# A change to a kernel

A Trainium2 kernel in Tile. Each change is traced through the code before it is run; then its result is given, and at the end why.

## The inputs

From the reference program:

~~~python
D_MODEL = 1024
BATCH = 1
SEQ = 1024
DEPTH = 1
CHUNK = 64
N_MEM = 256
N_MIXERS = 3
MIXER_W = D_MODEL
GDN_DK = 128
GDN_DV = 128
GDN_HEADS = MIXER_W // GDN_DV
GDN_KW = GDN_HEADS * GDN_DK
GDN_VW = GDN_HEADS * GDN_DV
GDN_QKV = 2 * GDN_KW + GDN_VW
CONV_K = 4
ML_DQK = 64
ML_DV = 128
ML_HEADS = MIXER_W // ML_DV
ML_KW = ML_HEADS * ML_DQK
ML_VW = ML_HEADS * ML_DV
SB_DH = 64
SB_HEADS = MIXER_W // SB_DH
SB_W = SB_HEADS * SB_DH
SB_BLOCK = 128
MEM_HEADS = 4
MEM_DH = 128
MEM_W = MEM_HEADS * MEM_DH
MIX_W = MIXER_W + MEM_W
GDN_IN = GDN_QKV + GDN_VW + 2 * GDN_HEADS + MEM_W
ML_IN = 2 * ML_KW + 2 * ML_VW + 2 * ML_HEADS + MEM_W
SB_IN = 3 * SB_W + MEM_W
D_FF = -(-8 * D_MODEL // (3 * 256)) * 256
N_GDN = (DEPTH + 2) // N_MIXERS
N_ML = (DEPTH + 1) // N_MIXERS
N_SB = DEPTH // N_MIXERS
EPS = 1e-6
kernel_name = "hybrid_gdn_mlstm_stickbreak_mem_trunk"
_drawn_inputs = setup_inputs
def setup_inputs(seed: int = 0) -> dict:
    key = jax.random.key(seed)
    ks = jax.random.split(key, 24)
    dt = jnp.exp(jax.random.uniform(ks[14], (N_GDN, GDN_HEADS), jnp.float32,
                                    minval=math.log(1e-3), maxval=math.log(1e-1)))
    return {
        "x": jax.random.normal(ks[0], (BATCH, SEQ, D_MODEL), jnp.float32),
        "mem": jax.random.normal(ks[1], (BATCH, N_MEM, D_MODEL), jnp.float32),
        "mem_norm": _gain(ks[2], (D_MODEL,)),
        "norm_pre_mix": _gain(ks[3], (DEPTH, D_MODEL)),
        "norm_post_mix": _gain(ks[4], (DEPTH, D_MODEL)),
        "norm_pre_ffn": _gain(ks[5], (DEPTH, D_MODEL)),
        "norm_post_ffn": _gain(ks[6], (DEPTH, D_MODEL)),
        "w_mem_kv": _w(ks[7], (DEPTH, D_MODEL, 2 * MEM_W), D_MODEL),
        "w_out": _w(ks[8], (DEPTH, MIX_W, D_MODEL), MIX_W),
        "w_ffn_in": _w(ks[9], (DEPTH, D_MODEL, 2 * D_FF), D_MODEL),
        "w_ffn_out": _w(ks[10], (DEPTH, D_FF, D_MODEL), D_FF),
        "gdn_w_in": _w(ks[11], (N_GDN, D_MODEL, GDN_IN), D_MODEL),
        "gdn_conv": _w(ks[12], (N_GDN, CONV_K, GDN_QKV), CONV_K),
        "gdn_a_log": jnp.log(jax.random.uniform(ks[13], (N_GDN, GDN_HEADS), jnp.float32, minval=1.0, maxval=16.0)),
        "gdn_dt_bias": dt + jnp.log(-jnp.expm1(-dt)),
        "gdn_out_norm": _gain(ks[15], (N_GDN, GDN_DV)),
        "ml_w_in": _w(ks[16], (N_ML, D_MODEL, ML_IN), D_MODEL),
        "ml_i_bias": 0.1 * jax.random.normal(ks[17], (N_ML, ML_HEADS), jnp.float32),
        "ml_f_bias": jax.random.uniform(ks[18], (N_ML, ML_HEADS), jnp.float32, minval=3.0, maxval=6.0),
        "ml_out_norm": _gain(ks[19], (N_ML, ML_DV)),
        "sb_w_in": _w(ks[20], (N_SB, D_MODEL, SB_IN), D_MODEL),
    }
def setup_inputs(seed=0):
    import zlib
    import numpy as np
    out = dict(_drawn_inputs(seed))
    spreads = {}
    factors = {'mem_norm': 8.0,
     'norm_post_mix': 3.5,
     'norm_pre_ffn': 3.261,
     'norm_post_ffn': 16.415,
     'gdn_out_norm': 20.37}
    for name, (base, spread) in spreads.items():
        noise = np.random.default_rng([zlib.crc32(name.encode()), seed]).standard_normal(out[name].shape)
        drawn = base * np.exp(spread * noise) if base else spread * noise
        out[name] = __import__('jax').numpy.asarray(drawn.astype(out[name].dtype))
    for name, factor in factors.items():
        out[name] = (out[name] * factor).astype(out[name].dtype)
    return out
~~~

## The kernel

This version passes the check below. Parts that the changes do not touch are left out, as marked.

~~~python
from contextlib import ExitStack
import numpy as np
import concourse.bass as bass
import concourse.tile as tile
from concourse import mybir
from concourse._compat import with_exitstack
F32 = mybir.dt.float32
F32R = mybir.dt.float32r
F16 = mybir.dt.float16
AF = mybir.ActivationFunctionType
ALU = mybir.AluOpType
AX = mybir.AxisListType
P = 128
S = 1024
D = 1024
NT = S // P
ND = D // P
H = 8
MH = 4
NM = 256
DFF = 2816
NF = DFF // P
HF = 512
EPS = 1e-6
# ... lines 25 to 31 stand in the diff
    nc = tc.nc
    PS = bass.MemoryType.PSUM
    const = ctx.enter_context(tc.tile_pool(name="const", bufs=1))
    ps = ctx.enter_context(tc.tile_pool(name="ps", bufs=1, space=PS))
    wp = ctx.enter_context(tc.tile_pool(name="wp", bufs=2))
    dram = ctx.enter_context(tc.tile_pool(name="dram", bufs=1, space=bass.MemoryType.DRAM))
    grow_d = dram.tile([H * NT, P], F32, name="grow_d")
    y_d = [dram.tile([P, S], F32, name=f"y_d{i}") for i in range(H + MH)]
    km_d = [dram.tile([P, NM], F32, name=f"km_d{i}") for i in range(MH)]
    vm_d = [dram.tile([P, HF], F32, name=f"vm_d{i}") for i in range(2)]
    h_d = [dram.tile([P, D], F32, name=f"h_d{i}") for i in range(NT)]
    def load_const(src, shape, dt, name):
        t = const.tile(shape, dt, name=name)
        nc.sync.dma_start(t, src)
        return t
    ident = load_const(a["ident"], [P, P], F32, "ident_sb")
    gcol = load_const(a["gcols"], [P, 3, ND], F32, "gcols_sb")
    epsc = const.tile([P, 8], F32, name="epsc")
# ... lines 50 to 56 stand in the diff
    small = ctx.enter_context(tc.tile_pool(name="small", bufs=2))
    def split(raw, shape, hitag, lotag, hb=None, lb=None, lo_eng=None):
        hi = wp.tile(shape, F32R, tag=hitag, name=hitag, bufs=hb)
        lo = wp.tile(shape, F32R, tag=lotag, name=lotag, bufs=lb)
        nc.scalar.copy(hi, raw)
        (lo_eng or nc.gpsimd).tensor_tensor(out=lo, in0=raw, in1=hi.bitcast(F32), op=ALU.subtract)
        return hi, lo
    def load_split(src, shape=(P, ND, P), zero_cols=None):
        raw = wp.tile(list(shape), F32, tag="raw", name="raw", bufs=2)
        if zero_cols is not None:
            nc.gpsimd.memset(raw, 0.0)
            nc.sync.dma_start(raw[:, :, :zero_cols], src)
        else:
            nc.sync.dma_start(raw, src)
        return split(raw, list(shape), "whi", "wlo", hb=3, lb=3)
    specs = [("ab", a["w_ab"])] + [("t", a["w_k"][i]) for i in range(MH)] + [("v", a["w_v"][i]) for i in range(ND // 2)]
    for h in range(H):
# ... lines 74 to 80 stand in the diff
    def next_w(idx=[0]):
        while len(wq) < min(idx[0] + 1 + AHEAD, len(specs)):
            kind, src = specs[len(wq)]
            wq.append(load_split(src, shape={"v": (P, 2, HF), "r": (P, D)}.get(kind, (P, ND, P)),
                                 zero_cols=16 if kind == "ab" else None))
        idx[0] += 1
        return wq[idx[0] - 1]
    def mm3(ps, whi, wlo, uhi, ulo, first, last):
        nc.tensor.matmul(ps, whi, uhi, start=first, stop=False)
# ... lines 90 to 107 stand in the diff
            w = nt * P
            nc.scalar.activation(hi_of(dt), pt[:, :w], AF.Copy, scale=g)
            nc.vector.scalar_tensor_tensor(out=lo_of(dt), in0=pt[:, :w], scalar=g,
                                           in1=hi_of(dt).bitcast(F32),
                                           op0=ALU.mult, op1=ALU.subtract)
    def rms_rows(src_tile, xn):
        junk = xp.tile([P, D], F32, tag="xj", name="xj")
        ss = small.tile([P, 1], F32, tag="ss", name="ss", bufs=6)
        nc.scalar.activation(junk, src_tile, AF.Square, accum_out=ss)
        rs = small.tile([P, 1], F32, tag="rstd", name="rstd", bufs=6)
        rstd_into(rs, ss, 1.0 / D, 1)
        nc.vector.tensor_scalar(out=xn, in0=src_tile, scalar1=rs, scalar2=None, op0=ALU.mult)
    for hf in range(2):
        xs = []
        for n in range(4):
            t = xp.tile([P, D], F32, tag="xin", name="xin", bufs=8)
            nc.sync.dma_start(t, a["x"][(hf * 4 + n) * P:(hf * 4 + n + 1) * P, :])
            rms_rows(t, t)
            xs.append(t)
        norm_transpose(xs, 0, lambda dt: uhi[hf][:, dt, :], lambda dt: ulo[hf][:, dt, :], 4)
    tri = load_const(a["tri"], [P, P], F32, "tri_sb")
    ident16 = load_const(a["ident16"], [P, P], F16, "ident16_sb")
    lvmask = load_const(a["lvmask"], [P, len(LEVELS), 64], F16, "lvmask_sb")
    mu = load_const(a["mu"], [P, P], F16, "mu_sb")
    convw = load_const(a["convw"], [P, 24, 4], F32, "convw_sb")
    onorm = load_const(a["onorm"], [P, 1], F32, "onorm_sb")
    alog = load_const(a["alog"].broadcast_to([P, H]), [P, H], F32, "alog_sb")
    dtb = load_const(a["dtb"].broadcast_to([P, H]), [P, H], F32, "dtb_sb")
    ones = const.tile([P, P], F32, name="ones_sb")
    nc.gpsimd.memset(ones, 1.0)
# ... lines 138 to 144 stand in the diff
            yield hf, pj
# ... lines 146 to 152 stand in the diff
    nc.vector.tensor_copy(ab, pab[:, :16 * NT].rearrange("p (n c) -> p c n", c=16))
    a_in = ab[:, 0:H, :]
    b_in = ab[:, H:2 * H, :]
    shp = [P, H, NT]
    def ct(name):
        return const.tile(shp, F32, name=name)
    def tmp(name):
        return xp.tile(shp, F32, tag=name, name=name, bufs=1)
    beta, neg_eg, eg_last, eg_tot, gc = ct("beta"), ct("neg_eg"), ct("eg_last"), ct("eg_tot"), ct("gc")
    t1 = tmp("t1")
    nc.scalar.activation(t1, b_in, AF.Exp, scale=-1.0)
    nc.vector.tensor_scalar(out=t1, in0=t1, scalar1=1.0, scalar2=None, op0=ALU.add)
    nc.vector.reciprocal(beta, t1)
# ... lines 166 to 169 left out
    nc.vector.scalar_tensor_tensor(out=na, in0=mx, scalar=-2.0, in1=adt, op0=ALU.mult, op1=ALU.add)
    nc.scalar.activation(e1, na, AF.Exp)
# ... lines 172 to 175 left out
    nc.vector.reciprocal(r1, d1)
    nc.vector.tensor_scalar(out=l1, in0=l1, scalar1=tiny, scalar2=None, op0=ALU.add)
    nc.vector.tensor_tensor(out=l1, in0=l1, in1=r1, op=ALU.mult)
    nc.vector.tensor_tensor(out=l1, in0=l1, in1=e1, op=ALU.mult)
    nc.vector.tensor_tensor(out=sp, in0=l1, in1=mx, op=ALU.add)
    ea = tmp("ea")
    nc.scalar.activation(ea[:, :, 0], alog, AF.Exp)
    nc.vector.tensor_scalar(out=ea[:, :, 1], in0=ea[:, :, 0], scalar1=-1.0, scalar2=None, op0=ALU.mult)
# ... lines 184 to 190 stand in the diff
    eg = tmp("eg")
    nc.scalar.activation(eg, gc, AF.Exp)
    nc.vector.tensor_scalar(out=neg_eg, in0=eg, scalar1=-1.0, scalar2=None, op0=ALU.mult)
    nc.scalar.activation(eg_tot.rearrange("p h n -> p (h n)"), pg[:, 64:128], AF.Exp)
    dl = tmp("dl")
# ... lines 196 to 202 stand in the diff
    nc.sync.dma_start(grow_d, grt)
    mp = xp
    mhi = mp.tile([P, ND, NM], F32R, name="mhi", bufs=1)
    mlo = mp.tile([P, ND, NM], F32R, name="mlo", bufs=1)
    ms = []
    for n in range(2):
        t = mp.tile([P, D], F32, tag="xin", name="min", bufs=8)
        nc.sync.dma_start(t, a["mem"][n * P:(n + 1) * P, :])
        rms_rows(t, t)
        ms.append(t)
# ... lines 213 to 225 stand in the diff
            dt = d2 * 2 + k
            for m in range(2):
                mh_ = mhi[:, dt, m * P:(m + 1) * P]
                ml_ = mlo[:, dt, m * P:(m + 1) * P]
                nc.tensor.matmul(pvm[m], mh_, whi[:, k, :], start=(dt == 0), stop=False)
                nc.tensor.matmul(pvm[m], mh_, wlo[:, k, :], start=False, stop=False)
                nc.tensor.matmul(pvm[m], ml_, whi[:, k, :], start=False, stop=(dt == ND - 1))
    for m in range(2):
        vm = mp.tile([P, HF], F32, tag="vm", name="vm")
        nc.vector.tensor_copy(vm, pvm[m])
        nc.sync.dma_start(vm_d[m], vm)
    s0.close()
    hp = s1.enter_context(tc.tile_pool(name="hp", bufs=1, side="right", reuse_waits="tile"))
    s1p = ExitStack()
    pp = s1p.enter_context(tc.tile_pool(name="pp", bufs=2, side="right", reuse_waits="tile"))
    C4 = 4
# ... lines 242 to 246 left out
    def u4(tag, bufs, dt=F32, name=None):
        return hp.tile([P, C4, P], dt, tag=tag, name=name or tag, bufs=bufs)
    def flat(t):
        return t.rearrange("p n c -> p (n c)")
    def b3(t):
        return t.rearrange("p (n c) -> p n c", c=P)
    def bc(col):
        return col.unsqueeze(2).broadcast_to([P, C4, P])
    def conv_silu(ct_i):
        cb = pp.tile([P, S + 4], F32, tag="cb", name="cb")
        nc.gpsimd.memset(cb[:, 0:4], 0.0)
        for hf, pj in proj():
            nc.scalar.copy(cb[:, 4 + hf * HF:4 + (hf + 1) * HF], pj)
        cv = pp.tile([P, NT, P], F32, tag="cv", name="cv", bufs=4)
        cf = flat(cv)
        w = convw[:, ct_i, :]
        nc.vector.tensor_scalar(out=cf, in0=cb[:, 4:], scalar1=w[:, 3:4], scalar2=None, op0=ALU.mult)
        for j in (2, 1, 0):
            nc.vector.scalar_tensor_tensor(out=cf, in0=cb[:, 1 + j:1 + j + S], scalar=w[:, j:j + 1],
                                           in1=cf, op0=ALU.mult, op1=ALU.add)
# ... lines 267 to 273 stand in the diff
    def sumsq(pt):
        ss = small.tile([P, C4], F32, tag="ss8", name="ss8", bufs=4)
        junk = u4("sq", 2, name="junk")
        for n in range(C4):
            nc.scalar.activation(junk[:, n, :], pt[:, n * P:(n + 1) * P], AF.Square, accum_out=ss[:, n:n + 1])
        return ss
    def p_k(h, st):
        st["kT"] = conv_silu(8 + h)
    def p_vq(h, st):
        st["vT"] = conv_silu(16 + h)
        st["qT"] = conv_silu(h)
    def p_z(h, st):
        zs = pp.tile([P, S], F32, tag="zs", name="zs")
# ... lines 287 to 299 stand in the diff
        kg = u4("kg", 3)
        nc.gpsimd.tensor_tensor(out=kg, in0=kh, in1=bc(eg_last[:, h, n0:n0 + C4]), op=ALU.mult)
        gr = u4("gr", 3)
        nc.sync.dma_start(flat(gr), grow_d[h * NT + n0:h * NT + n0 + C4, :].rearrange("n i -> (n i)")
                          .unsqueeze(0).broadcast_to([P, HF]))
        E = u4("E", 3)
        nc.gpsimd.tensor_tensor(out=E, in0=gr, in1=bc(gc[:, h, n0:n0 + C4]), op=ALU.subtract)
        nc.gpsimd.affine_select(out=E, in_=E, pattern=[[0, C4], [1, P]], compare_op=ALU.is_ge,
                                fill=-30000.0, base=0, channel_multiplier=-1)
# ... lines 309 to 315 stand in the diff
            nc.vector.scalar_tensor_tensor(out=at[:, n, :], in0=pkk[:, n * P:(n + 1) * P],
                                           scalar=beta[:, h, n0 + n:n0 + n + 1], in1=E[:, n, :],
                                           op0=ALU.mult, op1=ALU.mult)
        nc.gpsimd.affine_select(out=at, in_=at, pattern=[[0, C4], [1, P]], compare_op=ALU.not_equal,
                                fill=1.0, base=0, channel_multiplier=-1)
        ah = u4("ah", 2, F16)
        al = u4("al", 2, F16)
        nc.scalar.copy(flat(ah), flat(at))
        nc.gpsimd.tensor_tensor(out=flat(al), in0=flat(at), in1=flat(ah), op=ALU.subtract)
        st.update(khT=khT, kg=kg, gr=gr, E=E, ah=ah, al=al)
    def inverse(h, hf, hd, st):
        ah, al = st["ah"], st["al"]
# ... lines 328 to 334 stand in the diff
        for i, b in enumerate(LEVELS):
            def half(t, k):
# ... lines 337 to 343 stand in the diff
                out=Z.rearrange("p n (m two b) -> p n m two b", two=2, b=b)[:, :, :, 0, :],
                in0=pz[:, :C4 * 64].rearrange("p (n m b) -> p n m b", n=C4, b=b),
# ... lines 346 to 355 stand in the diff
                                    in1=half(T, 0), op=ALU.add)
# ... lines 357 to 374 stand in the diff
        st["uf"] = uf
    def vq(h, hf, hd, st):
        n0 = hf * C4
        pvt = transposes(hd["vT"][:, n0:n0 + C4, :], "pvt")
        vt = u4("vt", 2)
        nc.scalar.copy(flat(vt), pvt)
        qT = hd["qT"][:, n0:n0 + C4, :]
        pq = transposes(qT, "pq")
# ... lines 383 to 389 stand in the diff
        nc.gpsimd.tensor_tensor(out=gr, in0=qT, in1=gr, op=ALU.mult)
# ... lines 391 to 401 stand in the diff
                nc.tensor.matmul(pc[:, 0:P], khT[:, c, :], S0, start=True, stop=True)
                r = small.tile([P, P], F32, tag="r", name="r")
                nc.vector.scalar_tensor_tensor(out=r, in0=pc[:, 0:P], scalar=neg_eg[:, h, n:n + 1],
                                               in1=vt[:, c, :], op0=ALU.mult, op1=ALU.add)
            nc.tensor.matmul(pc[:, P:2 * P], uf[:, c, :], r, start=True, stop=True)
            vn = small.tile([P, P], F32, tag="vn", name="vn")
            nc.vector.tensor_scalar(out=vn, in0=pc[:, P:2 * P], scalar1=beta[:, h, n:n + 1],
                                    scalar2=None, op0=ALU.mult)
            if n < NT - 1:
                nc.tensor.matmul(pc[:, 2 * P:3 * P], kg[:, c, :], vn, start=True, stop=True)
                sn = small.tile([P, P], F32, tag="st", name="st", bufs=3)
                if n == 0:
                    nc.vector.tensor_copy(sn, pc[:, 2 * P:3 * P])
                else:
                    nc.vector.scalar_tensor_tensor(out=sn, in0=S0, scalar=eg_tot[:, h, n:n + 1],
                                                   in1=pc[:, 2 * P:3 * P], op0=ALU.mult, op1=ALU.add)
# ... lines 418 to 426 left out
    def post(h, hf, hd, st):
        rq, oss, os_ = st["rq"], st["oss"], st["os"]
        rq2 = small.tile([P, C4], F32, tag="rq2", name="rq2")
        nc.gpsimd.tensor_tensor(out=rq2, in0=rq, in1=rq, op=ALU.mult)
        nc.gpsimd.tensor_tensor(out=rq2, in0=rq2, in1=oss, op=ALU.mult)
        sc = small.tile([P, C4], F32, tag="sc", name="sc")
        rstd_into(sc, rq2, 1.0 / (128.0 * 128.0), C4)
        nc.gpsimd.tensor_tensor(out=sc, in0=sc, in1=rq, op=ALU.mult)
        nc.gpsimd.tensor_scalar(out=sc, in0=sc, scalar1=128.0 ** -0.5, scalar2=1.0, op0=ALU.mult, op1=ALU.mult)
        nc.gpsimd.tensor_tensor(out=os_, in0=os_, in1=bc(sc), op=ALU.mult)
        pyt = transposes(os_, "pyt")
        y = hd["zs"][:, hf * HF:(hf + 1) * HF]
        nc.vector.scalar_tensor_tensor(out=y, in0=pyt, scalar=onorm, in1=y, op0=ALU.mult, op1=ALU.mult)
        nc.sync.dma_start(y_d[h][:, hf * HF:(hf + 1) * HF], y)
    hd = [{} for _ in range(H)]
    st = [{} for _ in range(2 * H)]
    def stage(fn, u):
# ... lines 444 to 555 stand in the diff
        rstd_into(rs, ss, 1.0 / D, 1)
        return rs
    def post_mix(hf, acc):
# ... lines 559 to 568 stand in the diff
            nc.gpsimd.tensor_tensor(out=ss, in0=ss2[:, 0:1], in1=ss2[:, 1:2], op=ALU.add)
            rs = rstd1(ss)
            for d in range(2):
                ds_ = slice(d * HF, (d + 1) * HF)
                nc.vector.scalar_tensor_tensor(out=ht[:, ds_], in0=acc[n][d], scalar=rs, in1=grow[0][:, ds_],
                                               op0=ALU.mult, op1=ALU.mult)
# ... lines 575 to 592 stand in the diff
            ws[k] = (next_w(), next_w())
# ... lines 594 to 601 stand in the diff
                    dt == 0, dt == ND - 1)
        sg = gp.tile([P, HF], F32, tag="sg", name="sg")
        nc.scalar.activation(sg, pg, AF.Silu)
        nc.vector.tensor_tensor(out=sg, in0=pu, in1=sg, op=ALU.mult)
# ... lines 606 to 617 stand in the diff
        for k in range(k0, k1):
            for hf in range(2):
                if (k, hf) not in done:
                    ffn_in(k, hf)
        for k in range(k0, k1):
            raw = wp.tile([P, D], F32, tag="raw", name="raw")
            nc.sync.dma_start(raw, a["w_ffn_out"][k * P:(k + 1) * P, :])
            wh = fp.tile([P, D], F32R, tag="woh", name="woh", bufs=3)
            wl = fp.tile([P, D], F32R, tag="wol", name="wol", bufs=3)
            nc.scalar.copy(wh, raw)
            nc.gpsimd.tensor_tensor(out=wl, in0=raw, in1=wh.bitcast(F32), op=ALU.subtract)
            wos[k] = (wh, wl)
# ... lines 630 to 636 stand in the diff
                    gh, gl = gts[k]
                    wh, wl = wos[k]
                    nc.tensor.matmul(acc[d], gh[:, ts_], wh[:, ds_], start=(k == k0), stop=False)
                    nc.tensor.matmul(acc[d], gh[:, ts_], wl[:, ds_], start=False, stop=False)
                    nc.tensor.matmul(acc[d], gl[:, ts_], wh[:, ds_], start=False, stop=(k == k1 - 1))
            for d in range(2):
                ds_ = slice(d * HF, (d + 1) * HF)
                if gi == 0:
                    nc.vector.tensor_copy(facc[n][:, ds_], acc[d])
                else:
                    nc.vector.tensor_tensor(out=facc[n][:, ds_], in0=acc[d], in1=facc[n][:, ds_], op=ALU.add)
            if last:
                hr = fp.tile([P, D], F32, tag="hr", name="hr")
                nc.sync.dma_start(hr, h_d[n])
                sq = fp.tile([P, D], mybir.dt.bfloat16, tag="fsq", name="fsq", bufs=1)
                ss = small.tile([P, 1], F32, tag="ss", name="ss", bufs=6)
                nc.scalar.activation(sq, facc[n], AF.Square, accum_out=ss)
                rs = small.tile([P, 1], F32, tag="rstd", name="rstd", bufs=6)
# ... lines 655 to 659 left out
def _layout(inp):
# ... lines 661 to 665 left out
    def tiles(w):
        k, n = w.shape
        return c(w.reshape(k // P, P, n // P, P).transpose(2, 1, 0, 3))
    w_in = g["gdn_w_in"][0]
    lv = np.zeros((P, len(LEVELS), 64), np.float16)
    for i, b in enumerate(LEVELS):
        ev = [cc for cc in range(P) if (cc // b) % 2 == 0]
        for j, cc in enumerate(ev):
# ... lines 674 to 677 left out
        mu[k, k + 1] = -1.0
    return {
        "x": c(g["x"][0]),
        "mem": c(g["mem"][0]),
        "w_in": np.concatenate([tiles(w_in[:, :4096]), tiles(w_in[:, 4112:])], axis=0),
# ... lines 683 to 689 stand in the diff
                   .reshape(3, ND, P).transpose(2, 0, 1)),
        "grows": np.stack([g["norm_post_mix"][0], g["norm_post_ffn"][0]]),
        "convw": c(g["gdn_conv"][0].reshape(4, 24, P).transpose(2, 1, 0)),
        "onorm": c(g["gdn_out_norm"][0].reshape(P, 1)),
        "alog": c(g["gdn_a_log"][0:1]),
        "dtb": c(g["gdn_dt_bias"][0:1]),
        "ident": np.eye(P, dtype=np.float32),
# ... lines 697 to 717 left out
~~~

## The check

Each version is built for the chip and then run in the instruction-level simulator with its race detector on. The run must end, and the outputs must be finite and agree with the reference within bounds. A version can fail by a data race, a semaphore race, a deadlock, NaN or inf, wrong values, a read of memory that it has not written, or a refusal by the build. The simulator fills memory that was never written with NaN and refuses most reads of bytes that still belong to an earlier tile. Tile gives a tile its slot at its first write; tiles of one tag take their slots in the order in which the code first writes them, while other ready work may be reordered; a deadlock over slots is found when the kernel is built.

## Change 1, to the kernel above

~~~diff
--- before.py
+++ after.py
@@ -25,7 +25,8 @@
 MEM_SCALE = 128 ** -0.5
 LEVELS = (2, 4, 8, 16, 32, 64)
 AHEAD = 2
-KORD = list(range(H + MH))
+HO = (1, 0)
+KPAIRS = (tuple(range(6)), (5, 0, 1, 2, 3, 4))
 GROUPS = ((0, 2), (2, 4), (4, 7), (7, 10), (10, 13), (13, 16), (16, 19), (19, 22))
 @with_exitstack
 def trunk_kernel(ctx: ExitStack, tc: tile.TileContext, a: dict, out: bass.AP):
@@ -50,7 +51,7 @@
     mhalf = const.tile([P, 8], F32, name="mhalf")
     nc.gpsimd.memset(mhalf, -0.5)
     def rstd_into(dst, ss, scale, w):
-        t = small.tile([P, 8], F32, tag="rs", name="rs", bufs=3)
+        t = small.tile([P, 8], F32, tag="rs", name="rs", bufs=8)
         nc.gpsimd.tensor_scalar(out=t[:, :w], in0=ss, scalar1=scale, scalar2=EPS,
                                 op0=ALU.mult, op1=ALU.add)
         nc.gpsimd.tensor_tensor(out=dst, in0=t[:, :w], in1=mhalf[:, :w], op=ALU.pow)
@@ -74,7 +75,7 @@
         specs += [("t", a["w_in"][c]) for c in (8 + h, 16 + h, h, 24 + h)]
     specs += [("t", a["w_in"][32 + i]) for i in range(MH)]
     for _ in range(2):
-        specs += [("r", a["w_out"][k * P:(k + 1) * P, :]) for k in KORD]
+        specs += [("v", a["w_out"][d, kp]) for d in range(2) for kp in KPAIRS[d]]
     for k in range(NF):
         specs += [("t", a["w_ffn_in"][k]), ("t", a["w_ffn_in"][NF + k])]
     wq = []
@@ -90,18 +91,17 @@
         nc.tensor.matmul(ps, whi, ulo, start=False, stop=False)
         nc.tensor.matmul(ps, wlo, uhi, start=False, stop=last)
     s1 = ExitStack()
-    up = s1.enter_context(tc.tile_pool(name="up", bufs=1))
+    s1u = ExitStack()
+    up = s1u.enter_context(tc.tile_pool(name="up", bufs=1))
     uhi = [up.tile([P, ND, HF], F32R, name=f"uhi{i}") for i in range(2)]
     ulo = [up.tile([P, ND, HF], F32R, name=f"ulo{i}") for i in range(2)]
-    def gbank(name):
-        return ps.tile([P, HF], F32, tag="g", name=name, bufs=6)
-    def pbank(name):
-        return ps.tile([P, HF], F32, tag="pj", name=name, bufs=2)
+    def bank(tag, name):
+        return ps.tile([P, HF], F32, tag=tag, name=name, bufs=2)
     s0 = ExitStack()
     xp = s0.enter_context(tc.tile_pool(name="xp", bufs=2, side="right"))
-    def norm_transpose(xn, gi, hi_of, lo_of, nt):
+    def norm_transpose(xn, gi, hi_of, lo_of, nt, tags=("ms", "iv", "sc")):
         for dt in range(ND):
-            pt = gbank("pt")
+            pt = bank(tags[dt % len(tags)], "pt")
             for n in range(nt):
                 nc.tensor.transpose(pt[:, n * P:(n + 1) * P], xn[n][:, dt * P:(dt + 1) * P], ident)
             g = gcol[:, gi, dt:dt + 1]
@@ -138,7 +138,7 @@
     def proj():
         whi, wlo = next_w()
         for hf in range(2):
-            pj = pbank("pj")
+            pj = bank("pj", "pj")
             for dt in range(ND):
                 mm3(pj, whi[:, dt, :], wlo[:, dt, :], uhi[hf][:, dt, :], ulo[hf][:, dt, :],
                     dt == 0, dt == ND - 1)
@@ -146,7 +146,7 @@
     ab_c = xp.tile([16, S], F32, tag="abc", name="abc", bufs=1)
     for hf, pj in proj():
         nc.scalar.copy(ab_c[:, hf * HF:(hf + 1) * HF], pj[:16, :])
-    pab = gbank("pab")
+    pab = bank("ms", "pab")
     for n in range(NT):
         nc.tensor.transpose(pab[:, n * 16:(n + 1) * 16], ab_c[:, n * P:(n + 1) * P], ident[:16, :16])
     ab = xp.tile([P, 16, NT], F32, tag="abt", name="abt", bufs=1)
@@ -184,7 +184,7 @@
     gg = tmp("gg")
     nc.vector.tensor_tensor(out=gg, in0=sp, in1=ea[:, :, 1:2].broadcast_to(shp), op=ALU.mult)
     ggf = gg.rearrange("p h n -> p (h n)")
-    pg = gbank("pg")
+    pg = bank("ms", "pg")
     nc.tensor.matmul(pg[:, 0:64], tri, ggf, start=True, stop=True)
     nc.tensor.matmul(pg[:, 64:128], ones, ggf, start=True, stop=True)
     nc.vector.tensor_copy(gc.rearrange("p h n -> p (h n)"), pg[:, 0:64])
@@ -196,7 +196,7 @@
     nc.vector.tensor_tensor(out=dl.rearrange("p h n -> p (h n)"), in0=pg[:, 64:128],
                             in1=gc.rearrange("p h n -> p (h n)"), op=ALU.subtract)
     nc.scalar.activation(eg_last, dl, AF.Exp)
-    pgt = gbank("pgt")
+    pgt = bank("ms", "pgt")
     nc.tensor.transpose(pgt[:64, :P], gc.rearrange("p h n -> p (h n)"), ident)
     grt = xp.tile([64, P], F32, tag="grt", name="grt", bufs=1)
     nc.vector.tensor_copy(grt, pgt[:64, :P])
@@ -213,13 +213,13 @@
     norm_transpose(ms, 1, lambda dt: mhi[:, dt, :], lambda dt: mlo[:, dt, :], 2)
     for hm in range(MH):
         whi, wlo = next_w()
-        pk = gbank("pkm")
+        pk = bank("iv", "pkm")
         for dt in range(ND):
             mm3(pk[:, :NM], whi[:, dt, :], wlo[:, dt, :], mhi[:, dt, :], mlo[:, dt, :], dt == 0, dt == ND - 1)
         km = mp.tile([P, NM], F32, tag="km", name="km")
         nc.vector.tensor_copy(km, pk[:, :NM])
         nc.sync.dma_start(km_d[hm], km)
-    pvm = [gbank(f"pvm{i}") for i in range(2)]
+    pvm = [bank("sc", f"pvm{i}") for i in range(2)]
     for d2 in range(ND // 2):
         whi, wlo = next_w()
         for k in range(2):
@@ -267,7 +267,7 @@
         nc.scalar.activation(cf, cf, AF.Silu)
         return cv
     def transposes(src, name):
-        pt = gbank(name)
+        pt = bank("ms", name)
         for n in range(C4):
             nc.tensor.transpose(pt[:, n * P:(n + 1) * P], src[:, n, :], ident)
         return pt
@@ -287,13 +287,17 @@
         for hf, pj in proj():
             nc.scalar.activation(zs[:, hf * HF:(hf + 1) * HF], pj, AF.Silu)
         st["zs"] = zs
+    def k_norm(h, hf, hd, st):
+        pk = transposes(hd["kT"][:, hf * C4:(hf + 1) * C4, :], "pk")
+        kh = u4("kh", 2)
+        nc.scalar.copy(flat(kh), pk)
+        rk = small.tile([P, C4], F32, tag="rk", name="rk")
+        rstd_into(rk, sumsq(pk), 1.0, C4)
+        nc.vector.tensor_tensor(out=kh, in0=kh, in1=bc(rk), op=ALU.mult)
+        st["kh"] = kh
     def k_chain(h, hf, hd, st):
         n0 = hf * C4
-        pk = transposes(hd["kT"][:, n0:n0 + C4, :], "pk")
-        rk = small.tile([P, C4], F32, tag="rk", name="rk")
-        rstd_into(rk, sumsq(pk), 1.0, C4)
-        kh = u4("kh", 1)
-        nc.vector.tensor_tensor(out=kh, in0=b3(pk), in1=bc(rk), op=ALU.mult)
+        kh = st["kh"]
         khT = u4("khT", 3)
         pkt = transposes(kh, "pkt")
         nc.scalar.copy(flat(khT), pkt)
@@ -309,7 +313,7 @@
         nc.scalar.activation(flat(E), flat(E), AF.Exp)
         nc.scalar.activation(flat(gr), flat(gr), AF.Exp)
         at = u4("sq", 2, name="at")
-        pkk = gbank("pkk")
+        pkk = bank("ms", "pkk")
         for n in range(C4):
             nc.tensor.matmul(pkk[:, n * P:(n + 1) * P], khT[:, n, :], khT[:, n, :], start=True, stop=True)
         for n in range(C4):
@@ -328,7 +332,7 @@
         U = u4("U", 2, F16)
         T = u4("T", 2, F16)
         nc.vector.tensor_tensor(out=U, in0=ah, in1=mu.unsqueeze(1).broadcast_to([P, C4, P]), op=ALU.mult)
-        ptt = gbank("ptt").bitcast(F16)
+        ptt = bank("iv", "ptt").bitcast(F16)
         for n in range(C4):
             nc.tensor.transpose(ptt[:, n * P:(n + 1) * P], U[:, n, :], ident16)
         nc.scalar.copy(flat(T), ptt[:, :HF])
@@ -337,7 +341,7 @@
                 v = flat(t) if len(t.shape) == 3 else t
                 return v.rearrange("p (m two b) -> p m two b", two=2, b=b)[:, :, k, :]
             Z = zt[i]
-            pz = gbank("pz")
+            pz = bank("iv", "pz")
             for n in range(C4):
                 nc.tensor.matmul(pz[:, n * 64:(n + 1) * 64], ah[:, n, :], half(T[:, n, :], 0), start=True, stop=True)
             nc.vector.tensor_tensor(
@@ -346,10 +350,10 @@
                 in1=lvmask[:, i, :].rearrange("p (m b) -> p m b", b=b).unsqueeze(1)
                 .broadcast_to([P, C4, 64 // b, b]),
                 op=ALU.mult)
-            pT = gbank("pT")
+            pT = bank("iv", "pT")
             for n in range(C4):
                 nc.tensor.matmul(pT[:, n * 64:(n + 1) * 64], U[:, n, :], half(Z[:, n, :], 0), start=True, stop=True)
-            pU = gbank("pU")
+            pU = bank("iv", "pU")
             for n in range(C4):
                 nc.tensor.matmul(pU[:, n * 64:(n + 1) * 64], Z[:, n, :], half(U[:, n, :], 1), start=True, stop=True)
             nc.vector.tensor_tensor(out=half(T, 0), in0=pT[:, :C4 * 64].rearrange("p (m b) -> p m b", b=b),
@@ -357,18 +361,18 @@
             nc.vector.tensor_tensor(out=half(U, 1), in0=pU[:, :C4 * 64].rearrange("p (m b) -> p m b", b=b),
                                     in1=half(U, 1), op=ALU.add)
         e16 = u4("e16", 1, F16)
-        pe = gbank("pe")
+        pe = bank("iv", "pe")
         for n in range(C4):
             nc.tensor.matmul(pe[:, n * P:(n + 1) * P], ah[:, n, :], T[:, n, :], start=True, stop=False)
             nc.tensor.matmul(pe[:, n * P:(n + 1) * P], al[:, n, :], T[:, n, :], start=False, stop=True)
         nc.vector.tensor_tensor(out=e16, in0=ident.unsqueeze(1).broadcast_to([P, C4, P]), in1=b3(pe), op=ALU.subtract)
         v1 = u4("v1", 1, F16)
-        pv = gbank("pv")
+        pv = bank("iv", "pv")
         for n in range(C4):
             nc.tensor.matmul(pv[:, n * P:(n + 1) * P], e16[:, n, :], U[:, n, :], start=True, stop=True)
         nc.vector.tensor_tensor(out=v1, in0=b3(pv), in1=U, op=ALU.add)
         uf = u4("uf", 2)
-        pv = gbank("pv2")
+        pv = bank("iv", "pv2")
         for n in range(C4):
             nc.tensor.matmul(pv[:, n * P:(n + 1) * P], e16[:, n, :], v1[:, n, :], start=True, stop=True)
         nc.vector.tensor_tensor(out=uf, in0=b3(pv), in1=U, op=ALU.add)
@@ -383,7 +387,7 @@
         rq = small.tile([P, C4], F32, tag="rq", name="rq", bufs=4)
         rstd_into(rq, sumsq(pq), 1.0, C4)
         khT, E, gr = st["khT"], st["E"], st["gr"]
-        pqk = gbank("pqk")
+        pqk = bank("ms", "pqk")
         for n in range(C4):
             nc.tensor.matmul(pqk[:, n * P:(n + 1) * P], khT[:, n, :], qT[:, n, :], start=True, stop=True)
         nc.vector.tensor_tensor(out=E, in0=b3(pqk), in1=E, op=ALU.mult)
@@ -391,11 +395,11 @@
         st.update(vt=vt, rq=rq)
     def scan(h, hf, hd, st):
         khT, E, gr, kg, uf, vt = (st[k] for k in ("khT", "E", "gr", "kg", "uf", "vt"))
-        po = gbank("po")
+        po = bank("sc", "po")
         for c in range(C4):
             n = hf * C4 + c
             S0 = hd.get("S")
-            pc = gbank("pc")
+            pc = bank("sc", "pc")
             if n == 0:
                 r = vt[:, 0, :]
             else:
@@ -444,112 +448,134 @@
         if 0 <= u < 2 * H:
             fn(u // 2, u % 2, hd[u // 2], st[u])
     p_k(0, hd[0])
+    stage(k_norm, 0)
     for i in range(2 * H + 4):
         stage(scan, i - 2)
-        stage(post, i - 3)
         stage(inverse, i - 1)
         if i % 2 == 0 and i // 2 < H:
             p_vq(i // 2, hd[i // 2])
+        stage(k_chain, i)
+        stage(post, i - 3)
         stage(vq, i - 1)
-        stage(k_chain, i)
+        if i % 2 == 0:
+            stage(k_norm, i + 1)
         if i % 2 == 1 and i // 2 < H:
             p_z(i // 2, hd[i // 2])
             if i // 2 + 1 < H:
                 p_k(i // 2 + 1, hd[i // 2 + 1])
-    s1p.close()
-    s1m = ExitStack()
-    mp = s1m.enter_context(tc.tile_pool(name="mp", bufs=1, side="right", reuse_waits="tile"))
+            stage(k_norm, i + 1)
     def mem_q(hm):
-        kvr = mp.tile([P, 2 * NM], F32, tag="kvr", name="kvr")
+        kvr = hp.tile([P, 2 * NM], F32, tag="vt", name="kvr", bufs=2)
         nc.sync.dma_start(kvr[:, :NM], km_d[hm])
         for m in range(2):
             nc.sync.dma_start(kvr[:, NM + m * P:NM + (m + 1) * P], vm_d[m][:, hm * P:(hm + 1) * P])
-        kvh = mp.tile([P, 2 * NM], F32R, tag="kvh", name="kvh")
-        kvl = mp.tile([P, 2 * NM], F32R, tag="kvl", name="kvl")
+        kvh = hp.tile([P, 2 * NM], F32R, tag="kvh", name="kvh")
+        kvl = hp.tile([P, 2 * NM], F32R, tag="kvl", name="kvl")
         nc.scalar.copy(kvh, kvr)
         nc.vector.tensor_tensor(out=kvl, in0=kvr, in1=kvh.bitcast(F32), op=ALU.subtract)
+        qh = pp.tile([P, S], F32R, tag="cv", name="qh", bufs=4)
+        ql = pp.tile([P, S + 4], F32R, tag="cb", name="ql")
         for hf, pj in proj():
-            qh = mp.tile([P, HF], F32R, tag="qh", name="qh", bufs=2)
-            ql = mp.tile([P, HF], F32R, tag="ql", name="ql", bufs=2)
-            nc.scalar.copy(qh, pj)
-            nc.vector.tensor_tensor(out=ql, in0=pj, in1=qh.bitcast(F32), op=ALU.subtract)
-            yield hm, hf, qh, ql, kvh, kvl
-    def mem_attn(hm, hf, qh, ql, kvh, kvl):
-        pth = mp.tile([P, 2, HF], F32R, tag="pth", name="pth", bufs=2)
-        ptl = mp.tile([P, 2, HF], F32R, tag="ptl", name="ptl", bufs=2)
-        for n2 in range(2):
-            psc = gbank("psc")
-            for j in range(2):
-                t0 = (n2 * 2 + j) * P
-                o = psc[:, j * NM:(j + 1) * NM]
-                nc.tensor.matmul(o, qh[:, t0:t0 + P], kvh[:, :NM], start=True, stop=False)
-                nc.tensor.matmul(o, qh[:, t0:t0 + P], kvl[:, :NM], start=False, stop=False)
-                nc.tensor.matmul(o, ql[:, t0:t0 + P], kvh[:, :NM], start=False, stop=True)
-            mx2 = small.tile([P, 2], F32, tag="mx2", name="mx2")
-            nc.vector.tensor_reduce(out=mx2, in_=psc.rearrange("p (j m) -> p j m", j=2), axis=AX.X, op=ALU.max)
-            nb = small.tile([P, 2], F32, tag="nb", name="nb")
-            nc.vector.tensor_scalar(out=nb, in0=mx2, scalar1=-MEM_SCALE, scalar2=None, op0=ALU.mult)
-            pr = mp.tile([P, 2, NM], F32, tag="pr", name="pr", bufs=2)
-            sm = small.tile([P, 2], F32, tag="sm", name="sm")
-            for j in range(2):
-                nc.scalar.activation(pr[:, j, :], psc[:, j * NM:(j + 1) * NM], AF.Exp,
-                                     bias=nb[:, j:j + 1], scale=MEM_SCALE, accum_out=sm[:, j:j + 1])
-            rc = small.tile([P, 2], F32, tag="rc", name="rc")
-            nc.vector.reciprocal(rc, sm)
-            ptp = gbank("ptp").rearrange("p (m n c) -> p m n c", m=2, n=2)
-            for j in range(2):
-                nc.vector.tensor_scalar(out=pr[:, j, :], in0=pr[:, j, :], scalar1=rc[:, j:j + 1],
-                                        scalar2=None, op0=ALU.mult)
-                for m in range(2):
-                    nc.tensor.transpose(ptp[:, m, j, :], pr[:, j, m * P:(m + 1) * P], ident)
-            ts_ = slice(n2 * 2 * P, (n2 + 1) * 2 * P)
-            nc.scalar.copy(pth[:, :, ts_], ptp.rearrange("p m n c -> p m (n c)"))
-            nc.vector.tensor_tensor(out=ptl[:, :, ts_], in0=ptp.rearrange("p m n c -> p m (n c)"),
-                                    in1=pth[:, :, ts_].bitcast(F32), op=ALU.subtract)
-        return hm, hf, kvh, kvl, pth, ptl
-    def mem_pv(hm, hf, kvh, kvl, pth, ptl):
-        py = gbank("pym")
+            hs = slice(hf * HF, (hf + 1) * HF)
+            nc.scalar.copy(qh[:, hs], pj)
+            nc.vector.tensor_tensor(out=ql[:, hs], in0=pj, in1=qh[:, hs].bitcast(F32), op=ALU.subtract)
+        return hm, qh, ql, kvh, kvl
+    def mem_scores(hf, n2, hm, qh, ql, kvh, kvl):
+        psc = bank("ms", "psc")
+        for j in range(2):
+            t0 = (hf * 4 + n2 * 2 + j) * P
+            o = psc[:, j * NM:(j + 1) * NM]
+            nc.tensor.matmul(o, qh[:, t0:t0 + P], kvh[:, :NM], start=True, stop=False)
+            nc.tensor.matmul(o, qh[:, t0:t0 + P], kvl[:, :NM], start=False, stop=False)
+            nc.tensor.matmul(o, ql[:, t0:t0 + P], kvh[:, :NM], start=False, stop=True)
+        mx2 = small.tile([P, 2], F32, tag="mx2", name="mx2")
+        nc.vector.tensor_reduce(out=mx2, in_=psc.rearrange("p (j m) -> p j m", j=2), axis=AX.X, op=ALU.max)
+        nb = small.tile([P, 2], F32, tag="nb", name="nb")
+        nc.vector.tensor_scalar(out=nb, in0=mx2, scalar1=-MEM_SCALE, scalar2=None, op0=ALU.mult)
+        pr = hp.tile([P, 2, NM], F32, tag="E", name="pr", bufs=3)
+        sm = small.tile([P, 2], F32, tag="sm", name="sm")
+        for j in range(2):
+            nc.scalar.activation(pr[:, j, :], psc[:, j * NM:(j + 1) * NM], AF.Exp,
+                                 bias=nb[:, j:j + 1], scale=MEM_SCALE, accum_out=sm[:, j:j + 1])
+        rc = small.tile([P, 2], F32, tag="rc", name="rc")
+        nc.vector.reciprocal(rc, sm)
+        for j in range(2):
+            nc.vector.tensor_scalar(out=pr[:, j, :], in0=pr[:, j, :], scalar1=rc[:, j:j + 1],
+                                    scalar2=None, op0=ALU.mult)
+        return pr
+    def mem_pt(n2, pr, pth, ptl):
+        ptp = bank("iv", "ptp").rearrange("p (m n c) -> p m n c", m=2, n=2)
+        for j in range(2):
+            for m in range(2):
+                nc.tensor.transpose(ptp[:, m, j, :], pr[:, j, m * P:(m + 1) * P], ident)
+        ts_ = slice(n2 * 2 * P, (n2 + 1) * 2 * P)
+        for m in range(2):
+            src = ptp[:, m].rearrange("p n c -> p (n c)")
+            nc.scalar.copy(pth[m][:, ts_], src)
+            nc.vector.tensor_tensor(out=ptl[m][:, ts_], in0=src, in1=pth[m][:, ts_].bitcast(F32), op=ALU.subtract)
+    def mem_pv(hf, hm, kvh, kvl, pth, ptl):
+        py = bank("iv", "pym")
         for m in range(2):
             c0 = NM + m * P
-            mm3(py, kvh[:, c0:c0 + P], kvl[:, c0:c0 + P], pth[:, m, :], ptl[:, m, :], m == 0, m == 1)
-        ym = mp.tile([P, HF], F32, tag="pr", name="ym", bufs=2)
+            mm3(py, kvh[:, c0:c0 + P], kvl[:, c0:c0 + P], pth[m], ptl[m], m == 0, m == 1)
+        ym = hp.tile([P, HF], F32, tag="os", name="ym", bufs=2)
         nc.vector.tensor_copy(ym, py)
         nc.sync.dma_start(y_d[H + hm][:, hf * HF:(hf + 1) * HF], ym)
-    for hm in range(MH):
-        for args in mem_q(hm):
-            mem_pv(*mem_attn(*args))
-    s1m.close()
-    s1.close()
-    bp = ctx.enter_context(tc.tile_pool(name="bp", bufs=1, reuse_waits="tile"))
-    gp = ctx.enter_context(tc.tile_pool(name="gp", bufs=2, reuse_waits="tile"))
-    grow = []
-    for i in range(2):
-        t = const.tile([P, D], F32, name=f"grow{i}")
+    def mem_units():
+        for hm in range(MH):
+            cur = mem_q(hm)
+            for hf in HO:
+                tiles = {}
+                for n2 in range(2):
+                    yield hf, n2, cur, tiles
+    pend = []
+    def mem_finish():
+        hf, n2, cur, tiles, pr = pend.pop(0)
+        if n2 == 0:
+            tiles["h"] = [hp.tile([P, HF], F32R, tag="khT", name="pth", bufs=3) for _ in range(2)]
+            tiles["l"] = [hp.tile([P, HF], F32R, tag="kg", name="ptl", bufs=3) for _ in range(2)]
+        mem_pt(n2, pr, tiles["h"], tiles["l"])
+        if n2 == 1:
+            mem_pv(hf, cur[0], cur[3], cur[4], tiles["h"], tiles["l"])
+    for hf, n2, cur, tiles in mem_units():
+        pend.append((hf, n2, cur, tiles, mem_scores(hf, n2, *cur)))
+        if len(pend) > 1:
+            mem_finish()
+    mem_finish()
+    s1u.close()
+    s2y = ExitStack()
+    yp = s2y.enter_context(tc.tile_pool(name="yp", bufs=12, reuse_waits="tile"))
+    def load_row(pool, i):
+        t = pool.tile([P, D], F32, name=f"grow{i}", bufs=1)
         nc.sync.dma_start(t, a["grows"][i:i + 1, :].broadcast_to([P, D]))
-        grow.append(t)
-    uhi = [bp.tile([P, ND, HF], F32R, name=f"u2hi{i}") for i in range(2)]
-    ulo = [bp.tile([P, ND, HF], F32R, name=f"u2lo{i}") for i in range(2)]
-    s2 = ExitStack()
-    yp = s2.enter_context(tc.tile_pool(name="yp", bufs=2, side="right", reuse_waits="tile"))
-    xp = yp
+        return t
     def out_proj(hf):
-        acc = [[(pbank if n == 0 else gbank)(f"acc{n}_{d}") for d in range(2)] for n in range(4)]
-        for ki, k in enumerate(KORD):
-            yr = yp.tile([P, HF], F32, tag="yr", name="yr", bufs=3)
-            nc.sync.dma_start(yr, y_d[k][:, hf * HF:(hf + 1) * HF])
-            yh = yp.tile([P, HF], F32R, tag="yh", name="yh", bufs=3)
-            yl = yp.tile([P, HF], F32R, tag="yl", name="yl", bufs=3)
-            nc.scalar.copy(yh, yr)
-            nc.vector.tensor_tensor(out=yl, in0=yr, in1=yh.bitcast(F32), op=ALU.subtract)
-            whi, wlo = next_w()
+        ys = {}
+        acc = [[None, None] for _ in range(4)]
+        for d in range(2):
             for n in range(4):
-                ts_ = slice(n * P, (n + 1) * P)
-                for d in range(2):
-                    ds_ = slice(d * HF, (d + 1) * HF)
-                    o = acc[n][d]
-                    nc.tensor.matmul(o, yh[:, ts_], whi[:, ds_], start=(ki == 0), stop=False)
-                    nc.tensor.matmul(o, yh[:, ts_], wlo[:, ds_], start=False, stop=False)
-                    nc.tensor.matmul(o, yl[:, ts_], whi[:, ds_], start=False, stop=(ki == len(KORD) - 1))
+                acc[n][d] = bank(("pj", "ms", "sc", "iv")[n // 2 * 2 + d], f"acc{n}_{d}")
+            for ki, kp in enumerate(KPAIRS[d]):
+                whi, wlo = next_w()
+                for j in ((0, 1), (1, 0))[d]:
+                    k = 2 * kp + j
+                    if k not in ys:
+                        yr = yp.tile([P, HF], F32, tag="yr", name="yr", bufs=3)
+                        nc.sync.dma_start(yr, y_d[k][:, hf * HF:(hf + 1) * HF])
+                        yh = yp.tile([P, HF], F32R, tag="yh", name="yh")
+                        yl = yp.tile([P, HF], F32R, tag="yl", name="yl")
+                        nc.scalar.copy(yh, yr)
+                        nc.vector.tensor_tensor(out=yl, in0=yr, in1=yh.bitcast(F32), op=ALU.subtract)
+                        ys[k] = yh, yl
+                    yh, yl = ys[k]
+                    first = ki == 0 and j == d
+                    last = ki == len(KPAIRS[d]) - 1 and j == 1 - d
+                    for n in range(4):
+                        ts_ = slice(n * P, (n + 1) * P)
+                        o = acc[n][d]
+                        nc.tensor.matmul(o, yh[:, ts_], whi[:, j, :], start=first, stop=False)
+                        nc.tensor.matmul(o, yh[:, ts_], wlo[:, j, :], start=False, stop=False)
+                        nc.tensor.matmul(o, yl[:, ts_], whi[:, j, :], start=False, stop=last)
         return acc
     def rstd1(ss):
         rs = small.tile([P, 1], F32, tag="rstd", name="rstd", bufs=6)
@@ -559,10 +585,10 @@
         xs = []
         for n in range(4):
             tn = hf * 4 + n
-            ht = yp.tile([P, D], F32, tag="ht", name="ht", bufs=2)
-            xr = yp.tile([P, D], F32, tag="xr", name="xr", bufs=2)
+            ht = pt_.tile([P, D], F32, tag="ht", name="ht", bufs=2)
+            xr = pt_.tile([P, D], F32, tag="xr", name="xr", bufs=2)
             nc.sync.dma_start(xr, a["x"][tn * P:(tn + 1) * P, :])
-            ss2 = small.tile([P, 2], F32, tag="ss2", name="ss2", bufs=4)
+            ss2 = small.tile([P, 2], F32, tag="ss2", name="ss2", bufs=6)
             for d in range(2):
                 nc.scalar.activation(ht[:, d * HF:(d + 1) * HF], acc[n][d], AF.Square, accum_out=ss2[:, d:d + 1])
             ss = small.tile([P, 1], F32, tag="ss", name="ss", bufs=6)
@@ -575,18 +601,29 @@
             nc.vector.tensor_tensor(out=ht, in0=ht, in1=xr, op=ALU.add)
             nc.sync.dma_start(h_d[tn], ht)
             ss = small.tile([P, 1], F32, tag="ss", name="ss", bufs=6)
-            hn = yp.tile([P, D], F32, tag="hn", name="hn", bufs=8)
+            hn = pt_.tile([P, D], F32, tag="hn", name="hn", bufs=5)
             nc.scalar.activation(hn, ht, AF.Square, accum_out=ss)
             rs = rstd1(ss)
             nc.scalar.activation(hn, ht, AF.Copy, scale=rs)
             xs.append(hn)
         return xs
     def to_u2(hf, xs):
-        norm_transpose(xs, 2, lambda dt: uhi[hf][:, dt, :], lambda dt: ulo[hf][:, dt, :], 4)
-    xs0 = post_mix(0, out_proj(0))
-    acc1 = out_proj(1)
-    to_u2(0, xs0)
-    xs1 = post_mix(1, acc1)
+        norm_transpose(xs, 2, lambda dt: uhi[hf][:, dt, :], lambda dt: ulo[hf][:, dt, :], 4, ("ms",))
+    acc0 = out_proj(HO[0])
+    s1p.close()
+    s1.close()
+    bp = ctx.enter_context(tc.tile_pool(name="bp", bufs=1, side="right", reuse_waits="tile"))
+    uhi = [bp.tile([P, ND, HF], F32R, name=f"u2hi{i}") for i in range(2)]
+    ulo = [bp.tile([P, ND, HF], F32R, name=f"u2lo{i}") for i in range(2)]
+    s2 = ExitStack()
+    pt_ = s2.enter_context(tc.tile_pool(name="pt", bufs=2, side="right", reuse_waits="tile"))
+    grow = [load_row(pt_, 0)]
+    xs0 = post_mix(HO[0], acc0)
+    acc1 = out_proj(HO[1])
+    to_u2(HO[0], xs0)
+    s2y.close()
+    gp = ctx.enter_context(tc.tile_pool(name="gp", bufs=2, reuse_waits="tile"))
+    xs1 = post_mix(HO[1], acc1)
     gts, ws = {}, {}
     def ffn_in(k, hf):
         if k not in ws:
@@ -594,8 +631,8 @@
             gts[k] = (gp.tile([P, S], F32R, tag="gh", name="gh", bufs=3),
                       gp.tile([P, S], F32R, tag="gl", name="gl", bufs=3))
         gh, gl = gts[k]
-        pg = (pbank, gbank)[hf]("pg_")
-        pu = (pbank, gbank)[hf]("pu_")
+        pg = bank(("sc", "pj")[hf], "pg_")
+        pu = bank(("sc", "pj")[hf], "pu_")
         for pp_, w in zip((pg, pu), ws[k]):
             for dt in range(ND):
                 mm3(pp_, w[0][:, dt, :], w[1][:, dt, :], uhi[hf][:, dt, :], ulo[hf][:, dt, :],
@@ -606,12 +643,12 @@
         hs = slice(hf * HF, (hf + 1) * HF)
         nc.scalar.copy(gh[:, hs], sg)
         nc.vector.tensor_tensor(out=gl[:, hs], in0=sg, in1=gh[:, hs].bitcast(F32), op=ALU.subtract)
-    ffn_in(0, 0)
-    ffn_in(1, 0)
-    to_u2(1, xs1)
+    ffn_in(0, HO[0])
+    to_u2(HO[1], xs1)
     s2.close()
-    done = {(0, 0), (1, 0)}
+    done = {(0, HO[0])}
     fp = ctx.enter_context(tc.tile_pool(name="fp", bufs=2, side="right", reuse_waits="tile"))
+    grow.append(load_row(fp, 1))
     facc = [fp.tile([P, D], F32, name=f"facc{n}", bufs=1) for n in range(NT)]
     for gi, (k0, k1) in enumerate(GROUPS):
         wos = {}
@@ -630,7 +667,7 @@
         last = gi == len(GROUPS) - 1
         for n in range(NT):
             ts_ = slice(n * P, (n + 1) * P)
-            acc = [gbank(f"fo{d}") for d in range(2)]
+            acc = [bank(("ms", "iv")[d], f"fo{d}") for d in range(2)]
             for k in range(k0, k1):
                 for d in range(2):
                     ds_ = slice(d * HF, (d + 1) * HF)
@@ -683,7 +720,7 @@
         "w_ab": c(w_in[:, 4096:4112].reshape(ND, P, 16).transpose(1, 0, 2)),
         "w_k": tiles(g["w_mem_kv"][0][:, :512]),
         "w_v": c(g["w_mem_kv"][0][:, 512:].reshape(ND // 2, 2, P, HF).transpose(0, 2, 1, 3)),
-        "w_out": c(g["w_out"][0]),
+        "w_out": c(g["w_out"][0].reshape(6, 2, P, 2, HF).transpose(3, 0, 2, 1, 4)),
         "w_ffn_in": tiles(g["w_ffn_in"][0]),
         "w_ffn_out": c(g["w_ffn_out"][0]),
         "gcols": c(np.stack([g["norm_pre_mix"][0], g["mem_norm"], g["norm_pre_ffn"][0]])
~~~

### Trace

1. Hunks in order.
 - `KORD` becomes `HO = (1, 0)` and `KPAIRS`; tag `rs` goes from 3 to 8 slots.
 - The `w_out` specs become `[P,2,HF]` pieces.
 - Pool `up` gets its own stack `s1u`. The banks `g` (6) and `pj` (2) become `pj`, `ms`, `iv`, `sc` with 2 each.
 - Setup, inverse, vq and scan tiles are retagged.
 - `k_norm` is split from `k_chain`, with `kh` at 2 slots; the stage order changes.
 - Memory attention moves into `hp`/`pp` tags behind a one-unit `pend`.
 - `out_proj` runs d outermost with 12 cached `yh`/`yl`. The pools `yp`, `bp`, `pt_`, `gp`, `fp` move and `hn` gets 5 slots.
 - `ffn_in` and `fo` are retagged, the `grow` rows move, and the `w_out` layout changes.

2. PSUM total: four tags at 2 slots, each `[P, HF]` F32 = 2048 bytes, one bank. That is 8 banks, exactly the 8 that the Trainium skill's PSUM page gives. `ptt` viewed as F16 stays in its bank.

3. Setup. `norm_transpose` rotates ms, iv, sc, and each `pt` is read by ACT and DVE before reuse. `pab`, `pg`, `pgt` are one after another in ms, and `pg`'s last reader is `dl`. `pvm` holds both sc slots while `pkm` uses iv, so nothing needs a third sc.

4. Scan: `po` and four `pc` share sc. For n=0, `pc` is first written by the `uf` matmul; `po` is presumably filled from `E` and `vn` in lines left out. `po` occupies one slot for the unit and each `pc` needs the other. Chunk c+1's `pc` waits for chunk c's `sn` read, which needs no new sc bank. The printed lines give no cycle.

5. Inverse: in one level `pz` dies at the write of `Z`, then `pT` and `pU` coexist, two slots in iv. The next `pz` waits for the DVE add that reads `pT`, which needs only `pT`. Then `pe`, `pv`, `pv2` are sequential. Closed.

6. Does `k_norm` always precede `k_chain`? `stage(k_norm, 0)` comes before the loop. i=0: `k_chain(0)`, then `k_norm(1)`. i=1: `k_chain(1)`, `p_k(1)`, `k_norm(2)`. i=14 gives `k_norm(15)`; i=15 asks for unit 16, stopped by `0 <= u < 2 * H`. `kT` of head (i+1)/2 is produced just above. Two `kh` slots hold units i and i+1. ACT reads `pk` from PSUM and DVE scales `kh` in SBUF, both legal; GpSimd touches only SBUF.

7. Tag `cv` has 4 slots. At i=2 the tiles kT0, vT0, qT0, kT1 exist and `p_vq` writes vT1, qT1. vT1 takes kT0's slot, freed by `k_norm(1)` at i=0. qT1 needs vT0 or qT0 freed by `vq(1)`, which now comes after `k_chain(2)` and `post`. Does `vq(1)` then wait on qT1 by way of ms order? Its `pvt` follows the `pkt` and `pkk` of `k_chain(2)`. Those need kh(2), made from kT1, and the scaling by `beta` and `E`; none needs qT1. The DVE work of `k_chain(2)` is ready and may go ahead of qT1's blocked write. `post(-1)` is absent; at i=4 `post(1)` depends on `scan(1)`, issued at i=3. No cycle. At i=3 kT2 takes a slot freed by `vq(1)` or `k_norm(3)`.

8. Three-slot tags at i=3: khT, kg, gr, E for unit 3 need unit 0, released by `scan(0)` at i=2. Two-slot `sq`: at(3) is released by ah(3), al(3), whose slots come from `inverse(1)` at i=2. Two-slot `ah` closes the same way. `zs` for head h+2 is written at i=2h+5, after `post(2h+1)` at i=2h+4.

9. Memory phase. `kvh` and `kvl` take `hp`'s default of 1 slot. At the change of head, head 0's last unit is still in `pend` when `mem_q(1)` writes `kvh`. So that write waits for `mem_pv` of head 0, placed later in code. Does that `mem_pv` need anything of head 1? `mem_finish` uses iv, `khT`, `kg`, `os` and a finished `pr`; head 1's `psc` is in ms and its `pr` in a different E slot. It is ready and may be reordered ahead, so this costs time but makes no cycle. Had `ptp` been in ms after `psc`, it would have locked.

10. `khT` with 3 slots: a half uses two `pth`; the next half's second waits on `mem_pv` of the first, whose two `ptp` and `pym` precede it in iv. Last trip: the trailing `mem_finish()` has n2=1, so `mem_pv` runs. Shapes: `qh` 4096 bytes in `cv`, `ql` S+4 in `cb`, `kvr` 2048 in `vt`; all equal to their tags. `t0 = (hf*4+n2*2+j)*P` reaches 7·128, within S. `cur` has five members, matching `*cur`; indices 3 and 4 are kvh and kvl.

11. `w_out`: rows are (2·kp+j)·128+p and columns d·512+c. `reshape(6,2,P,2,HF).transpose(3,0,2,1,4)` gives (d,kp,p,j,c), so `[d, kp]` is `(P,2,HF)`. Consumption follows the specs' order, d then KPAIRS[d]. d=0: start at kp 0, j 0; stop at kp 5, j 1. d=1: start at kp 5, j 1 (`j == d`); stop at kp 4, j 0. All 12 k occur once, and each accumulator owns a bank, so no `first_mm` clears another's bits.

12. Banks in `out_proj`: n=0,1 use pj (d0) and ms (d1); n=2,3 use sc and iv. Two per tag. The 12 `yh` live through d=1; the second half's wait on the first half's reads, already issued.

13. `to_u2(HO[0])` uses ms only, queued behind acc1's ms banks, which `post_mix(HO[1])` frees later. That routine's `hn` has 5 slots: xs0 holds 4, n=0 takes the fifth, n=1 blocks until `to_u2` frees one. Does n=1's block keep ms held? acc[0] and acc[1] are read by the Squares and the products into `ht` (2 slots) before `hn` is written. Both ms banks are freed, `to_u2` runs, then `hn` frees. No cycle.

14. `ffn_in(0, 1)` uses pj, after acc1's pj reads; `to_u2(HO[1])` uses ms. `done` skips (0,1), and (0,0) uses sc. Three `whi` slots hold ws[0]'s two and a prefetch. `fo` takes ms and iv, two slots each.

15. Pools: right side closes `pp` then `hp`, then `bp`, `pt_`; left side `up`, `yp`, `gp` follow one another, with `reuse_waits`. In the loop phase `hp` gains 2+4 KiB while `const` loses 8. `yp` is 6+24+24 = 54 KiB against `up`'s 64. `yp`+`bp`+`pt_` = 54+64+40 = 158, plus `wp` 32 and about 10 of const and small: near 200. The `fp` phase falls by 4. `zt`'s size is in lines left out, so the loop phase total cannot be formed, but its net growth is not positive. `grow[0]` is loaded before `post_mix`; `grow[1]` before the final output.

16. Weighing: no fault follows from the printed lines. The riskiest new access is the single-slot `kvh` write across the pending unit, closed by `bank("iv", "ptp")` being independent of head 1; the 5-slot `hn` is next. Residual risk is a slot deadlock or space through unseen lines. The forecast is a pass.

Verdict before the run: it passes the check (chance of passing: 80 in 100).

### Result

The version passed the check.

## Why change 1 passed

A near version deadlocked:

~~~text
DeadlockException: Deadlock detected!
Tile pt_9363 (needed by I-9364, InstMatmult from kernel.py::106) is waiting for a slot of tag 'iv' of pool 'ps' (bufs=2); all of that tag's slots are held by acc2_1_9174, acc3_1_9175.
Tile pt_9370 (needed by I-9371, InstMatmult from kernel.py::106) is waiting for a slot of tag 'sc' of pool 'ps' (bufs=2); all of that tag's slots are held by acc2_0_8918, acc3_0_8919.
Tile whi_9520 (needed by I-9522, InstTensorCopy from kernel.py::62) is waiting for a slot of tag 'whi' (without tag= or offset=, a tile's tag is its name) of pool 'wp' (bufs=3); all of that tag's slots are held by whi_9298, whi_9328, whi_9514.
[cut]
~~~

From that version to this one:

~~~diff
--- before.py
+++ after.py
@@ -609,5 +609,5 @@
         return xs
     def to_u2(hf, xs):
-        norm_transpose(xs, 2, lambda dt: uhi[hf][:, dt, :], lambda dt: ulo[hf][:, dt, :], 4)
+        norm_transpose(xs, 2, lambda dt: uhi[hf][:, dt, :], lambda dt: ulo[hf][:, dt, :], 4, ("ms",))
     acc0 = out_proj(HO[0])
     s1p.close()
~~~

The most fragile place is `to_u2(HO[0], xs0)`, traced while the eight banks of `acc1` are still full. Tag `hn` has `bufs=5`: `xs0` holds four, half `HO[1]` tile n=0 takes the fifth, and n=1 can write `hn` only after the transposes of `xs0` have read a tile for the last time. Each of the eight `dt` rounds reads all four tiles, so `to_u2` must reach its last round first.

With `("ms",)` it needs only the banks of `acc0_1` and `acc1_1`. `post_mix` reads both, by the Square and the product into `ht`, before it writes `hn` for n=1, so they come free.

The near version omits that argument and falls back to `tags=("ms", "iv", "sc")`. Its message shows `pt_9363` waiting for `iv`, held by `acc2_1_9174` and `acc3_1_9175`, and `pt_9370` waiting for `sc`, held by `acc2_0_8918` and `acc3_0_8919`. Those are banks of n=2 and n=3, whose tiles come after the blocked `hn`. The rest of the cycle is inferred, because the message is cut. The write of `hn` for n=1 also first-writes that tile's second `ss`. Tiles of tag `ss` are first written in code order, so the first `ss` of n=2, and with it the product that reads `acc[2]`, waits behind the blocked `hn`. The rule comes from code and message: transposes must not need banks whose release depends on those same transposes. The build found this cycle, so no program reached a chip.

The trace in hindsight. The forecast was right. Step 13 decided it: it placed `to_u2(HO[0])` in ms only, counted five `hn` slots, and showed that both ms banks are read before n=1 blocks. It did not say that iv or sc there would lock; the near run adds that. Step 4 rested on left-out lines for the filling of `po`, and step 15 could not form the loop phase total because `zt` is left out. The pass settles both doubts for the build and the simulator, along with the single-slot `kvh` of step 9.

To carry over. When PSUM banks are split into small tags and a routine runs between producing accumulators and reading them, check which accumulators hold each tag it uses, and whether their readers wait, directly or behind an earlier tile of the same tag, for an SBUF slot that the routine itself must free.
